# A change to a kernel

A Trainium2 kernel in raw Bass. Each change is traced through the code before it is run; then its result is given, and at the end why.

## The inputs

From the reference program:

~~~python
D_MODEL = 2048
BATCH = 1
SEQ = 256
DEPTH = 4
CHUNK = 64
Q_BLOCK = 128
N_MIXERS = 3
N_A = (DEPTH + 2) // 3
N_B = (DEPTH + 1) // 3
N_C = DEPTH // 3
PLE_DIM = 256
ROPE_THETA = 10000.0
EPS = 1e-6
DA_HEAD_DIM = 128
DA_V_DIM = 2 * DA_HEAD_DIM
DA_HEADS = D_MODEL // DA_V_DIM
DA_WIDTH = DA_HEADS * DA_V_DIM
MLA_NOPE = 128
MLA_ROPE = 64
MLA_V = 128
MLA_HEADS = D_MODEL // MLA_V
MLA_Q_RANK = 512
MLA_KV_RANK = 512
MLA_WIDTH = MLA_HEADS * MLA_V
LRU_WIDTH = D_MODEL
LRU_BLOCKS = 8
LRU_BLOCK = LRU_WIDTH // LRU_BLOCKS
CONV_WIDTH = 4
LRU_C = 8.0
F32 = jnp.float32
DEPTH_2 = 2
N_A_LAYERS = DEPTH_2 // 2
N_B_LAYERS = DEPTH_2 - N_A_LAYERS
SSD_EXPAND = 2
SSD_D_INNER = SSD_EXPAND * D_MODEL
SSD_HEAD_DIM = 64
SSD_N_HEADS = SSD_D_INNER // SSD_HEAD_DIM
SSD_N_GROUPS = 8
SSD_HEADS_PER_GROUP = SSD_N_HEADS // SSD_N_GROUPS
SSD_D_STATE = 128
SSD_CONV_W = 4
SSD_CHUNK = 256
SSD_BC_DIM = SSD_N_GROUPS * SSD_D_STATE
SSD_CONV_DIM = SSD_D_INNER + 2 * SSD_BC_DIM
def setup_inputs(seed=0):
    out = dict(first_inputs(seed))
    for name, value in second_inputs(seed + 1).items():
        if name != "x":
            out[name + "_2"] = value
    return out
def setup_inputs(seed=0):
    import zlib
    import numpy as np
    out = dict(_drawn_inputs(seed))
    spreads = {}
    factors = {'a_lambda_k1': 5.25,
     'a_lambda_q2': 3.025,
     'b_cq_norm': 8.0,
     'b_ckv_norm': 8.0,
     'b_q_nope_norm': 8.0,
     'b_q_rope_norm': 8.0,
     'b_k_nope_norm': 8.0,
     'b_k_rope_norm': 8.0,
     'c_b_a': 41.33,
     'c_b_x': 8.0,
     'ple_norm': 3.669,
     'ada_b_2': 8.0,
     'ln_g_2': 3.936,
     'ln_b_2': 4.018,
     'a_conv_b_2': 8.0,
     'a_D_2': 64.0,
     'a_norm_g_2': 26.151}
    for name, (base, spread) in spreads.items():
        noise = np.random.default_rng([zlib.crc32(name.encode()), seed]).standard_normal(out[name].shape)
        drawn = base * np.exp(spread * noise) if base else spread * noise
        out[name] = __import__('jax').numpy.asarray(drawn.astype(out[name].dtype))
    for name, factor in factors.items():
        out[name] = (out[name] * factor).astype(out[name].dtype)
    return out
~~~

## The kernel

This version passes the check below. Parts that the changes do not touch are left out, as marked.

~~~python
from contextlib import ExitStack, contextmanager
import math
import numpy as np
import concourse.bass as bass
from concourse import mybir
F32 = mybir.dt.float32
F32R = mybir.dt.float32r
I32 = mybir.dt.int32
ALU = mybir.AluOpType
ACT = mybir.ActivationFunctionType
AX = mybir.AxisListType
MUL, ADD, SUB, MAX, MIN = ALU.mult, ALU.add, ALU.subtract, ALU.max, ALU.min
P = 128
SEQ = 256
D = 2048
DT = D // P
DEPTH = 4
SLOT = 16
HALF = SLOT // 2 * P
RAW, SPLIT = 4, 2
A_HEADS = 8
B_PAIRS = 8
# ... lines 23 to 41 left out
NVEC = _at
# ... lines 43 to 46 left out
_at = 0
for _name, _n in CONST_PARTS:
# ... lines 49 to 54 stand in the diff
    def __init__(self, counts, who):
        self.k, self.i, self.per, self.bank = {}, None, {}, 0
        self.counts, self.who = counts, who
    def at(self, name, more=0):
        k = self.k.get(name, 0) + more
        n = self.per.get(name, 0)
        if self.i is None or n == 0:
            return max(k, 0)
        return self.i * n + k
    def next(self, name, n=1):
        self.k[name] = self.k.get(name, 0) + n
        return self.at(name)
# ... lines 67 to 71 left out
    def loop(self, eng, name, first, last):
        per = self.counts.get((self.who, name), {})
        start = dict(self.k)
        with eng.Fori(first, last) as i:
            self.i, self.per = i, per
            for n, v in per.items():
                self.k[n] = self.k.get(n, 0) - first * v
            inside = dict(self.k)
            yield i
            seen = {n: v - inside.get(n, 0) for n, v in self.k.items() if v != inside.get(n, 0)}
        self.i, self.per = None, {}
        assert seen == per, (self.who, name, seen)
        self.k = {n: start.get(n, 0) + (last - first) * seen.get(n, 0) for n in set(start) | set(seen)}
# ... lines 85 to 91 stand in the diff
    def sem(name):
        return ctx.enter_context(nc.semaphore(name))
    h = sb("h", [P, DT, SEQ])
    raw = [sb(f"w_raw{n}", [P, SLOT * P]) for n in range(RAW)]
    w_hi = [sb(f"w_hi{n}", [P, SLOT * P], F32R) for n in range(SPLIT)]
    w_lo = [sb(f"w_lo{n}", [P, SLOT * P], F32R) for n in range(SPLIT)]
    p_hi, p_lo = sb("p_hi", [P, DT, SEQ], F32R), sb("p_lo", [P, DT, SEQ], F32R)
    q_hi, q_lo = sb("q_hi", [P, DT, SEQ], F32R), sb("q_lo", [P, DT, SEQ], F32R)
    c_hi, c_lo = sb("c_hi", [P, 8, SEQ], F32R), sb("c_lo", [P, 8, SEQ], F32R)
    vec = sb("vec", [P, NVEC])
# ... lines 102 to 104 left out
    rstd = sb("rstd", [P, SEQ])
    acc = sb("acc", [P, SEQ])
    sq = sb("sq", [P, 2, SEQ])
    rsn = sb("rsn", [P, 3, SEQ])
# ... lines 109 to 115 left out
    def view(at, *shape):
        n = int(np.prod(shape))
        assert at + n <= scratch.shape[1], (at + n, scratch.shape)
        v = scratch[:, at:at + n]
        if len(shape) == 2:
            v = v.rearrange("p (a b) -> p a b", a=shape[0])
        if len(shape) == 3:
            v = v.rearrange("p (a b c) -> p a b c", a=shape[0], b=shape[1])
        return v
    G = [ctx.enter_context(nc.psum_tensor(f"g{n}", [P, 512], F32)) for n in range(2)]
    bN = ctx.enter_context(nc.psum_tensor("norm_bank", [P, 512], F32))
    bR = ctx.enter_context(nc.psum_tensor("rope_bank", [P, 512], F32))
    bT = ctx.enter_context(nc.psum_tensor("turn_bank", [P, 512], F32))
    bS = [ctx.enter_context(nc.psum_tensor(f"score_bank{n}", [P, 512], F32)) for n in range(2)]
    bO = ctx.enter_context(nc.psum_tensor("out_bank", [P, 512], F32))
    small_in = sem("small_in")
    h_in = sem("h_in")
    p_in = sem("p_in")
    landed = [sem(f"landed{n}") for n in range(RAW)]
    hi_ready, lo_ready = sem("hi_ready"), sem("lo_ready")
    half_used = sem("half_used")
    tile_done, tile_taken = sem("tile_done"), sem("tile_taken")
    x_hi, x_lo = sem("x_hi"), sem("x_lo")
    res_ready = sem("res_ready")
    squared, summed = sem("squared"), sem("summed")
    norm_summed, factor_ready = sem("norm_summed"), sem("factor_ready")
    rot_done, rot_read = sem("rot_done"), sem("rot_read")
    scaled, cos_done, roped = sem("scaled"), sem("cos_done"), sem("roped")
    turn_done, turn_read = sem("turn_done"), sem("turn_read")
    scored, score_read, maxed, exped = sem("scored"), sem("score_read"), sem("maxed"), sem("exped")
    weighted, mixed, mixed_read, y_ready = sem("weighted"), sem("mixed"), sem("mixed_read"), sem("y_ready")
# ... lines 147 to 153 stand in the diff
    soft_in, soft_out = sem("soft_in"), sem("soft_out")
    gates_in, gates_out, chain_in, chain_out = sem("gates_in"), sem("gates_out"), sem("chain_in"), sem("chain_out")
    gated, conv_done = sem("gated"), sem("conv_done")
    ada_in, ada_z, ada_out, mod_ready = sem("ada_in"), sem("ada_z"), sem("ada_out"), sem("mod_ready")
    swap_in, dt_ready, conved = sem("swap_in"), sem("dt_ready"), sem("conved")
    masked, rows_done, rows_read, decayed = sem("masked"), sem("rows_done"), sem("rows_read"), sem("decayed")
    m_ready, yd_done, s_y_ready, s_sq = sem("m_ready"), sem("yd_done"), sem("s_y_ready"), sem("s_sq")
    s_sum, cb_done, cb_read, gluon = sem("s_sum"), sem("cb_done"), sem("cb_read"), sem("gluon")
# ... lines 162 to 166 left out
    def K(name, n=None, rows=P):
        a = CON[name]
        w = dict(CONST_PARTS)[name] if n is None else n
        return con[0:rows, a:a + w]
# ... lines 171 to 173 left out
    at = 0
# ... lines 175 to 181 left out
    gz = view(at, 2, SEQ); at += 2 * SEQ
    zc = view(at, 2, SEQ); at += 2 * SEQ
# ... lines 184 to 193 stand in the diff
    bsk = view(7 * SEQ, 2, SEQ)
    b_pe = view(9 * SEQ, SEQ)
# ... lines 196 to 214 left out
    s_y = view(8 * SEQ, 4, SEQ)
# ... lines 216 to 234 left out
        c = Steps(counts, "sp")
# ... lines 236 to 252 left out
    def _(pe):
        c = Steps(counts, "pe")
        def slot():
            c.next("slot")
            pe.wait_ge(lo_ready, c.at("slot") * 2 + -1)
            return (c.k["slot"] - 1) % SPLIT
        def second_half():
            pe.wait_ge(lo_ready, c.at("slot") * 2)
        def tile(w, blocks, hi, lo, ks, fresh=False, arriving=0):
# ... lines 262 to 277 left out
        def norm(mats, srcs, need, value):
            pe.wait_ge(factor_ready, c.at("norm"))
            pe.wait_ge(need, value)
            for n, s in enumerate(srcs):
                last = pe.matmul(bN[:, 0:SEQ], mats, s, start=n == 0, stop=n == len(srcs) - 1)
            last.then_inc(norm_summed, 1)
            c.next("norm")
# ... lines 285 to 305 left out
        def square_tiles(hi, lo, arriving=0):
            w = slot()
            tile(w, range(SLOT), hi, lo, range(SLOT), arriving=arriving)
        def mod_slot(m, fresh=False):
# ... lines 310 to 324 left out
        def mod_columns():
            pe.wait_ge(tile_taken, c.at("tile"))
            g = G[c.bank]
            c.bank ^= 1
            for e in range(2):
# ... lines 330 to 351 stand in the diff
                    square_tiles(*y)
            gates(*x)
        def a_turn_weights():
            turn([sm[:, 0, 0:P], sm[:, 0, P:2 * P], sm[:, 0, 2 * P:3 * P]], weighted, c.next("weighted"))
        def a_mix():
            pe.wait_ge(turn_read, c.at("turn"))
            pe.wait_ge(y_ready, c.at("mixed"))
# ... lines 359 to 362 left out
                                 start=False, stop=True)
# ... lines 364 to 370 stand in the diff
                if first and j == 0:
# ... lines 372 to 396 left out
        def layer_a(x, y):
            hi, lo = x
# ... lines 399 to 409 stand in the diff
            c.bank = 0
            mod_slot(0, fresh=True)
# ... lines 412 to 460 left out
        def layer_b(x, y):
            hi, lo = x
            for n in range(9):
# ... lines 464 to 466 left out
                if n in (4, 8):
                    c.next("sq_head", 4)
                    norm(K("avg_512"), [b_csq[:, n - 4 + m] for m in range(4)], sq_head, c.k["sq_head"])
            norm(K("avg_64"), [bsq[:, 0]], sq_head, c.next("sq_head"))
            rotate(b_cs[:, 0], K("swap_64"))
# ... lines 472 to 486 stand in the diff
                if n == 0:
                    model_norm()
            with c.loop(pe, "c_in", 1, 3):
                for _ in range(4):
                    square_tiles(*x)
            for g in range(5):
                if g < 4:
                    w = slot()
                    pe.wait_ge(x_lo, c.next("x", 5 if g == 3 else 1))
                    for n in range(8):
                        k = 4 * (g % 2) + 2 * (n // 4)
# ... lines 498 to 505 stand in the diff
            pe.wait_ge(masked, c.next("rows"))
            pe.wait_ge(rows_read, c.at("rows", -1))
            ones = K("ones")
            pe.matmul(bR[:, 0:SEQ], ones[0:64], s_acm[0], start=True, stop=True)
            pe.matmul(bS[1][:, 0:SEQ], ones[64:P], s_acm[1], start=True, stop=True).then_inc(rows_done, 1)
# ... lines 511 to 598 left out
        def d_head(prev, first=False):
# ... lines 600 to 635 left out
        for layer in range(DEPTH):
# ... lines 637 to 646 left out
    def _(act):
        c = Steps(counts, "act")
        def link(ins):
            ins.then_inc(act_step, 1)
            act.wait_ge(act_step, c.next("act"))
# ... lines 652 to 654 left out
        def hi_ahead(half, ahead=2):
            k = c.k["slot"] + ahead - 1
            cols = slice(half * HALF, (half + 1) * HALF)
            if half == 0:
                act.wait_ge(landed[k % RAW], c.fours("slot", ahead - 1) * 16)
            act.activation(w_hi[k % SPLIT][:, cols], raw[k % RAW][:, cols], ACT.Copy).then_inc(hi_ready, 1)
# ... lines 661 to 665 left out
        def tick(tiles=1, read=False):
            c.next("slot")
            if tiles == 1:
                act.wait_ge(half_used, c.next("half"))
            else:
                act.wait_ge(tile_done, c.at("tile", (tiles + 1) // 2))
            hi_ahead(0)
            act.wait_ge(tile_done, c.next("tile", tiles))
            hi_ahead(1)
            if read:
                act.wait_ge(tile_taken, c.at("tile"))
        def tail(n, hi, gain, sem_, value, par):
            hold(sem_, value)
            act.activation(hi[:, n], h[:, n], ACT.Copy, scale=gain).then_inc(x_hi, 1)
            hold(summed, c.at("sum", -1))
            act.activation(sq[:, par], h[:, n], ACT.Square).then_inc(squared, 1)
            c.next("sum")
        def factor(dst, eps="eps_6"):
            act.wait_ge(factor_ready, c.at("norm"))
# ... lines 685 to 717 stand in the diff
                    tail(i * 4 + j, x[0], vec[:, bass.ds(i * 4 + (a + j), 1)], tile_taken, c.at("tile"), j % 2)
            factor(rstd[:])
            gates(y[0], VEC["norm_gain"] + (layer + 1) * DT, layer == DEPTH - 1)
        def turned(dst, src):
            act.wait_ge(turn_done, c.next("turn"))
# ... lines 723 to 737 left out
        def a_head(y, i, prev, first):
            for j in range(8):
# ... lines 740 to 744 left out
                if j in (1, 2, 3, 4):
                    factor(rsn[:, (j - 1) % 2])
                if j == 1 and prev:
                    turned(pt, bT[:, 0:384])
# ... lines 749 to 755 stand in the diff
                    turned(vtok[:, :, (j - 5) * P:(j - 4) * P], bT[:, 0:SEQ].rearrange("p (a b) -> p a b", a=2))
                if j in (6, 7):
                    sigmoid(zc[:, j - 6], clamped, c.next("clamped"))
                if j == 7:
                    a_softmax()
                if j % 2 == 0:
                    tick()
                if j in (3, 7):
                    c.next("tile")
# ... lines 765 to 777 stand in the diff
            act.activation(dst, src, ACT.Square).then_inc(sq_head, 1)
        def b_y_hi(y, i):
            hold(y_ready, c.next("y"))
            act.activation(y[0][:, bass.ds(i * 2, 2), :], b_yo.rearrange("p (a b) -> p a b", a=2), ACT.Copy).then_inc(x_hi, 1)
# ... lines 782 to 788 stand in the diff
                squares(bsq[:, n], bq[:, n])
            tick()
# ... lines 791 to 802 left out
            sigmoid(b_zc[:, 0], clamped, c.next("clamped"))
            if prev:
                b_y_hi(y, i - 1)
# ... lines 806 to 811 stand in the diff
                               accum_out=tiny[:, 8 + 2 * s:9 + 2 * s])
                last = act.activation(b_sm[:, s, P:384], b_sm[:, s, P:384], ACT.Exp, bias=tiny[:, 5 + 2 * s:6 + 2 * s],
                                      accum_out=tiny[:, 9 + 2 * s:10 + 2 * s])
            last.then_inc(exped, 1)
            c.next("tile")
        def layer_b(layer, x, y):
            for n in range(9):
# ... lines 819 to 826 left out
                else:
                    squares(bsq[:, 0], b_cs[:, 0])
                if n == 4:
                    factor(b_rq)
# ... lines 831 to 841 stand in the diff
        def softplus(e, u, w, l):
            act.wait_ge(soft_in, c.next("soft"))
            act.activation(e, u, ACT.Exp, scale=-1.0).then_inc(soft_out, 1)
# ... lines 845 to 866 left out
        def layer_c(layer, x, y):
# ... lines 868 to 876 left out
            for g in range(5):
# ... lines 878 to 884 left out
                for j in range(4):
# ... lines 886 to 892 left out
                    if g < 4 and j == 0:
# ... lines 894 to 903 stand in the diff
            act.activation(c_hi[:, 0:2], p_raw, ACT.Copy).then_inc(p_hi_ready, 1)
        def modulated(hi, at, norm=False):
            for i in range(4):
                for j in range(4):
# ... lines 908 to 910 left out
                    act.activation(hi[:, n], h[:, n], ACT.Identity, bias=mod[:, bass.ds(i * 4 + (at + j), 1)],
                                   scale=mod[:, bass.ds(i * 4 + (at + DT + j), 1)]).then_inc(x_hi, 1)
# ... lines 913 to 1019 left out
        for n, (sin, half) in enumerate(((sin_a, cos_a), (sin_b, cos_b))):
# ... lines 1021 to 1026 left out
        link(act.activation(b, b, ACT.Exp, scale=-1.0))
        link(act.activation(b, b, ACT.Ln, bias=1.0))
        act.activation(b, b, ACT.Exp, scale=-1.0).then_inc(ada_z, 1)
# ... lines 1030 to 1046 left out
        for layer in range(DEPTH):
# ... lines 1048 to 1057 left out
    def _(dve):
        c = Steps(counts, "dve")
        def link(ins):
            ins.then_inc(dve_step, 1)
            dve.wait_ge(dve_step, c.next("dve"))
        def lo_half(half, ahead=2):
            k = c.k["slot"] + ahead - 1
            cols = slice(half * HALF, (half + 1) * HALF)
            dve.wait_ge(hi_ready, c.at("slot", ahead) * 2 + (half - 1) if half == 0 else c.at("slot", ahead) * 2)
            dve.tensor_tensor(w_lo[k % SPLIT][:, cols], raw[k % RAW][:, cols], w_hi[k % SPLIT][:, cols], SUB).then_inc(lo_ready, 1)
        def begin():
            c.next("slot")
            lo_half(0)
        def take():
            dve.wait_ge(tile_done, c.next("tile"))
            g = G[c.bank][:, 0:SEQ]
            c.bank ^= 1
            return g
# ... lines 1076 to 1084 left out
        def mod_columns(i, at):
            two = lambda base: bass.ds(i * 4 + (base + at), 2)
            dve.tensor_tensor(mod[:, two(0)], take()[:, 0:2], vec[:, two(VEC["ada_b"])], ADD).then_inc(tile_taken, 1)
        def tail(n, x, gain):
            dve.wait_ge(x_hi, c.next("x"))
            dve.scalar_tensor_tensor(x[1][:, n], h[:, n], gain, x[0][:, n], MUL, SUB).then_inc(x_lo, 1)
        def factor():
# ... lines 1092 to 1128 stand in the diff
                for j in range(4):
                    n = i * 4 + j
                    begin()
                    g = take()
                    dve.tensor_tensor(h[:, n], g, h[:, n], ADD).then_inc(tile_taken, 1)
# ... lines 1134 to 1153 left out
        def a_finish(j):
            factor()
            for e in range(2):
                last = dve.tensor_tensor(gz[:, e], gz[:, e], rsn[:, 2], MUL)
            link(last)
            for e in range(2):
                last = dve.scalar_tensor_tensor(yo[:, e * SEQ:(e + 1) * SEQ], bO[:, e * SEQ:(e + 1) * SEQ],
                                                tiny[:, 16 + 2 * j + e:17 + 2 * j + e], gz[:, e], MUL, MUL)
            last.then_inc(y_ready, 1)
            dve.wait_ge(y_ready, c.next("y"))
# ... lines 1164 to 1167 left out
        def a_head(y, i, prev, first, jl):
            for j in range(8):
# ... lines 1170 to 1203 left out
                if j == 7:
# ... lines 1205 to 1212 left out
                    last.then_inc(maxed, 1)
                if j % 2 == 0:
                    mod_tick(j // 2)
                if j in (3, 7):
                    mod_columns(i, 64 * jl + j // 2 - 1)
# ... lines 1218 to 1230 stand in the diff
        def b_scale(buf, gain, fac):
            dve.scalar_tensor_tensor(buf, buf, gain, fac, MUL, MUL).then_inc(scaled, 1)
            c.next("scaled")
        def rope(dst, sin, other):
            dve.wait_ge(rot_done, c.next("rot"))
# ... lines 1236 to 1239 left out
        def b_finish():
# ... lines 1241 to 1244 left out
            dve.wait_ge(mixed, c.next("mixed"))
            dve.tensor_tensor(b_yo, bO[:], b_gz.rearrange("p a b -> p (a b)"), MUL).then_inc(y_ready, 1)
            dve.wait_ge(y_ready, c.next("y"))
        def b_y_lo(y, i):
# ... lines 1249 to 1255 stand in the diff
            for n in range(3):
                g = take()
                dve.wait_ge(weighted, c.at("exped"))
# ... lines 1259 to 1292 left out
            begin()
            g = take()
# ... lines 1295 to 1300 stand in the diff
            dve.wait_ge(score_read, c.at("scored"))
            for s in range(2):
                dve.tensor_reduce(tiny[:, 4 + 2 * s:5 + 2 * s], b_sm[:, s, 0:P], AX.X, MAX, negate=True)
                last = dve.tensor_reduce(tiny[:, 5 + 2 * s:6 + 2 * s], b_sm[:, s, P:384], AX.X, MAX, negate=True)
            last.then_inc(maxed, 1)
# ... lines 1306 to 1313 left out
        def layer_b(layer, x, y):
            for n in range(9):
# ... lines 1316 to 1321 left out
                if n < 8:
                    name = "b_cq_norm" if n < 4 else "b_ckv_norm"
                    dve.wait_ge(x_hi, c.next("x"))
                    dve.scalar_tensor_tensor(c_lo[:, n], b_cs[:, n % 2], V(name, n % 4), c_hi[:, n], MUL, SUB).then_inc(x_lo, 1)
                    dve.wait_ge(x_lo, c.at("x"))
            c.next("norm", 2)
            factor()
            b_scale(b_cs[:, 0], V("b_kr"), rsn[:, 0])
# ... lines 1330 to 1340 stand in the diff
            out_and_gates(layer, x, y)
        def softplus(z, e, u, w, l, out):
            dve.scalar_tensor_tensor(u, z, -1.0, z, MUL, MAX).then_inc(soft_in, 1)
            dve.wait_ge(soft_out, c.next("soft"))
            dve.tensor_scalar(u, e, 1.0, None, ADD).then_inc(soft_in, 1)
# ... lines 1346 to 1371 left out
        def layer_c(layer, x, y):
# ... lines 1373 to 1393 left out
            def finish(n):
                dve.wait_ge(sig_ready, c.next("sig"))
                link(dve.tensor_tensor(c_gz[:, n % 2], c_gz[:, n % 2], c_zc[:, n % 2], MUL))
                dve.tensor_tensor(c_gz[:, n % 2], c_gz[:, n % 2], xc[:, n], MUL).then_inc(gated, 1)
            def low(n):
                dve.wait_ge(x_hi, c.next("x"))
                dve.tensor_tensor(y[1][:, n], c_gz[:, n % 2], y[0][:, n], SUB).then_inc(x_lo, 1)
                dve.wait_ge(x_lo, c.at("x"))
# ... lines 1402 to 1406 left out
            for g in range(5):
                if g < 4:
                    c.next("slot")
                    for n in range(8):
                        t_ = take()
                        m = 2 * (n // 4) + n % 2
                        bias = V("c_b_x" if n % 4 > 1 else "c_b_a", 4 * g + m)
# ... lines 1414 to 1417 left out
                for j in range(4):
# ... lines 1419 to 1422 left out
                    else:
# ... lines 1424 to 1427 left out
                        t_ = take()
                        dve.tensor_tensor(c_gz[:, j % 2], t_, rstd[:], MUL).then_inc(tile_taken, 1)
# ... lines 1430 to 1435 stand in the diff
                        c_split(g + 1)
# ... lines 1437 to 1440 left out
                if g:
# ... lines 1442 to 1448 stand in the diff
        def split_p(layer):
            dve.wait_ge(p_hi_ready, c.next("p"))
            dve.tensor_tensor(c_lo[:, 0:2], p_raw, c_hi[:, 0:2], SUB).then_inc(p_ready, 1)
# ... lines 1452 to 1564 left out
                def low(j):
                    n = i * 4 + j
                    x1 = ln_c[:, j]
                    link(dve.tensor_scalar(x1, h[:, n], mod[:, bass.ds(i * 4 + (64 + j), 1)],
                                           mod[:, bass.ds(i * 4 + (48 + j), 1)], MUL, ADD))
                    dve.wait_ge(x_hi, c.next("x"))
                    dve.tensor_tensor(q_lo[:, n], x1, q_hi[:, n], SUB).then_inc(x_lo, 1)
                    if j == 3:
                        dve.wait_ge(x_lo, c.at("x"))
# ... lines 1574 to 1718 left out
        for n, layer in enumerate((0, 3)):
# ... lines 1720 to 1733 left out
        for layer in range(DEPTH):
# ... lines 1735 to 1746 left out
    def _(pool):
        c = Steps(counts, "pool")
        def add_squares(j, n_first):
            pool.wait_ge(squared, c.next("sq"))
            if n_first:
                pool.wait_ge(norm_summed, c.at("model_norm"))
                pool.tensor_copy(acc[:], sq[:, j % 2]).then_inc(summed, 1)
            else:
                pool.wait_ge(summed, c.at("sq", -1))
                pool.tensor_tensor(acc[:], acc[:], sq[:, j % 2], ADD).then_inc(summed, 1)
# ... lines 1757 to 1764 left out
        def clamp(dst, src):
            pool.wait_ge(tile_taken, c.at("tile"))
# ... lines 1767 to 1795 stand in the diff
                if j in (2, 3, 4, 5):
                    n = j - 2
                    pool.wait_ge(scaled, c.next("scaled"))
# ... lines 1799 to 1804 left out
        def layer_a(layer):
            c.next("norm")
            a_head(False)
# ... lines 1808 to 1817 stand in the diff
        def b_pair(prev):
            pool.wait_ge(scaled, c.next("scaled", 3))
            cosine(bq[:, 2])
            c.next("scaled", 2)
            for s in range(2):
                c.next("tile", 12 if s == 0 else 2)
                clamp(b_zc[:, s], b_gz[:, s])
            c.next("tile")
            c.next("turn", 3 if prev else 1)
        def layer_b(layer):
            c.next("norm")
            c.next("tile", 9)
            pool.wait_ge(scaled, c.next("scaled"))
            cosine(b_cs[:, 0])
            b_pair(False)
# ... lines 1833 to 1842 stand in the diff
            c.next("tile", DT - 4)
            for g in range(5):
                c.next("tile", 8 if 0 < g < 4 else 12 if g == 0 else 0)
# ... lines 1846 to 1854 stand in the diff
            pool.wait_ge(sig_ready, c.next("sig"))
            pool.tensor_tensor(buf, buf, s_zc[n % 2], MUL).then_inc(gluon, 1)
            c.next("gluon")
        def s_mask_rows(i, par, m):
            pool.wait_ge(rows_done, c.at("rows"))
# ... lines 1860 to 1911 left out
        def layer_d():
# ... lines 1913 to 1919 left out
            def s_gate():
# ... lines 1921 to 1923 left out
                pool.tensor_scalar(d_zc[:], d_gz[:], SIG_MIN, None, MAX).then_inc(clamped, 1)
                c.next("gluon")
                pool.wait_ge(sig_ready, c.next("sig"))
                pool.tensor_tensor(d_gz[:], d_gz[:], d_zc[:], MUL).then_inc(gluon, 1)
            head()
# ... lines 1929 to 1934 stand in the diff
            elif layer == 1:
# ... lines 1936 to 1949 left out
def _ple_slots(w_out, w_gate, w_proj):
    proj = _slots(_blocks(w_proj).reshape(-1, P, P))
    gate = _square_slots(w_gate)
    return [proj[0:1], _square_slots(w_out), gate[0:8], proj[1:2], gate[8:16]]
def _layout(i):
    slots = []
    ada = i["ada_w_2"].reshape(2, 2, 8, P, 24, SEQ).transpose(0, 4, 1, 3, 2, 5).reshape(96, P, SLOT * P)
    for layer in range(DEPTH):
        j = layer // 3
        if layer in (0, 3):
# ... lines 1960 to 2011 left out
    two = lambda v: np.concatenate([v, v])
# ... lines 2013 to 2117 left out
~~~

## The check

Each version is built for the chip and then run in the instruction-level simulator with its race detector on. The run must end, and the outputs must be finite and agree with the reference within bounds. A version can fail by a data race, a semaphore race, a deadlock, NaN or inf, wrong values, a read of memory that it has not written, or a refusal by the build. The simulator fills memory that was never written with NaN and refuses most reads of bytes that still belong to an earlier tile.

## Change 1, to the kernel above

~~~diff
--- before.py
+++ after.py
@@ -49,6 +49,43 @@
     CON[_name] = _at
     _at += _n
 NCON = _at
+PER_LOOP = {
+    ('sp', 'slots'): {'slot': 4},
+    ('pe', 'a_heads'): {'slot': 12, 'tile': 14, 'norm': 5, 'sq_head': 4, 'scaled': 4, 'rot': 4, 'turn': 3, 'roped': 4, 'score_read': 2, 'weighted': 1, 'mixed': 1, 'mixed_read': 1},
+    ('pe', 'outs'): {'tile': 4, 'slot': 4},
+    ('pe', 'gates'): {'tile': 4, 'slot': 4},
+    ('pe', 'b_pairs'): {'sq_head': 5, 'weighted': 1, 'score_read': 2, 'rot': 1, 'tile': 15, 'slot': 8, 'norm': 3, 'turn': 3, 'scaled': 5, 'roped': 1, 'mixed': 1},
+    ('pe', 'c_in'): {'tile': 4, 'slot': 4},
+    ('pe', 's_pairs'): {'tile': 36, 'slot': 28, 'norm': 2, 'turn': 8, 'x': 2, 'gluon': 20, 'cb': 2, 'rows': 8, 'yd': 8, 's_sum': 8},
+    ('pe', 'd_pairs'): {'weighted': 2, 'score_read': 6, 'tile': 20, 'mixed': 2, 'slot': 20, 'turn': 12},
+    ('pe', 'd_out'): {'tile': 8, 'slot': 4},
+    ('act', 'start'): {'sum': 4},
+    ('act', 'a_heads'): {'act': 9, 'slot': 12, 'norm': 5, 'half': 12, 'tile': 14, 'turn': 3, 'clamped': 2, 'sig': 2, 'maxed': 1, 'mixed': 1, 'y': 1},
+    ('act', 'outs'): {'tile': 4, 'sum': 4, 'half': 4, 'slot': 4},
+    ('act', 'gates'): {'half': 4, 'act': 8, 'clamped': 4, 'tile': 4, 'sum': 4, 'slot': 4, 'sig': 4, 'res': 4},
+    ('act', 'b_pairs'): {'tile': 15, 'y': 1, 'half': 6, 'act': 7, 'clamped': 2, 'slot': 8, 'norm': 3, 'maxed': 1, 'turn': 3, 'sig': 2},
+    ('act', 'c_in'): {'tile': 4, 'half': 4, 'slot': 4},
+    ('act', 'gates_last'): {'tile': 4, 'res': 4, 'half': 4, 'act': 8, 'clamped': 4, 'slot': 4, 'sig': 4},
+    ('act', 's_pairs'): {'tile': 36, 'y': 2, 'half': 20, 'act': 42, 'clamped': 20, 'slot': 28, 'norm': 2, 'sig': 20, 'rows': 8, 's_y': 8},
+    ('act', 'd_pairs'): {'tile': 20, 'y': 2, 'half': 20, 'act': 4, 'clamped': 2, 'slot': 20, 'maxed': 2, 'turn': 12, 'sig': 2},
+    ('act', 'd_out'): {'tile': 8, 'slot': 4},
+    ('dve', 'start'): {'x': 4},
+    ('dve', 'a_heads'): {'dve': 6, 'x': 1, 'slot': 12, 'tile': 14, 'norm': 5, 'scaled': 4, 'rot': 4, 'sig': 2, 'scored': 2, 'exped': 1, 'y': 1},
+    ('dve', 'outs'): {'tile': 4, 'x': 4, 'slot': 4},
+    ('dve', 'gates'): {'tile': 4, 'slot': 4, 'sig': 4, 'dve': 4, 'x': 4, 'res': 4},
+    ('dve', 'b_pairs'): {'exped': 1, 'tile': 15, 'scaled': 5, 'y': 1, 'dve': 2, 'scored': 2, 'x': 1, 'mixed': 1, 'rot': 1, 'slot': 8, 'norm': 3, 'sig': 2},
+    ('dve', 'c_in'): {'tile': 4, 'dve': 12, 'slot': 4},
+    ('dve', 'gates_last'): {'tile': 4, 'res': 4, 'dve': 4, 'slot': 4, 'sig': 4},
+    ('dve', 's_pairs'): {'tile': 36, 'y': 2, 'dve': 64, 'x': 2, 'slot': 28, 'norm': 2, 'turn': 8, 'glued': 20, 'gluon': 20, 'cb': 2, 'rows': 8, 'yd': 8},
+    ('dve', 'd_pairs'): {'exped': 2, 'tile': 20, 'y': 2, 'dve': 4, 'scored': 6, 'x': 2, 'mixed': 2, 'slot': 20, 'gluon': 2},
+    ('dve', 'd_out'): {'tile': 8, 'slot': 4},
+    ('pool', 'squares'): {'sq': 4},
+    ('pool', 'a_heads'): {'tile': 14, 'scaled': 4, 'sig': 2, 'turn': 3},
+    ('pool', 'b_pairs'): {'scaled': 5, 'turn': 3, 'sig': 2, 'tile': 15},
+    ('pool', 'gates_last'): {'sig': 4, 'tile': 4},
+    ('pool', 's_pairs'): {'norm': 2, 'sig': 20, 'gluon': 20, 'cb': 2, 'rows': 8, 'decayed': 8, 's_sq': 8},
+    ('pool', 'd_heads'): {'tile': 10, 'gluon': 1, 'sig': 1},
+}
 A_SLOTS = 8 * A_HEADS
 PLE_SLOTS = 1 + DT + 8 + 1 + 8
 class Steps:
@@ -85,7 +122,7 @@
 def program(nc, t, counts):
     ctx = ExitStack()
     with ctx:
-        _program(nc, ctx, t, counts)
+        _program(nc, ctx, t, PER_LOOP)
 def _program(nc, ctx, t, counts):
     def sb(name, shape, dt=F32):
         return ctx.enter_context(nc.sbuf_tensor(name, shape, dt))
@@ -147,7 +184,7 @@
     clamped, sig_ready = sem("clamped"), sem("sig_ready")
     trig_in, trig_out = sem("trig_in"), sem("trig_out")
     lam_in, lam_sum, lam_exp, lam_ready = sem("lam_in"), sem("lam_sum"), sem("lam_exp"), sem("lam_ready")
-    p_ready, p_hi_ready = sem("p_ready"), sem("p_hi_ready")
+    p_ready, p_hi_ready, proj_done = sem("p_ready"), sem("p_hi_ready"), sem("proj_done")
     sq_head = sem("sq_head")
     dve_step, act_step = sem("dve_step"), sem("act_step")
     act_passed, pool_passed = sem("act_passed"), sem("pool_passed")
@@ -184,10 +221,10 @@
     sm = view(at, 2, 384); at += 768
     pt = sm[:, 1]
     yo = view(at, 512); at += 512
-    proj = view(0, 8, SEQ)
     zg = view(8 * SEQ, 2, SEQ)
     sg = view(10 * SEQ, 2, SEQ)
-    p_raw = view(13 * SEQ, 2, SEQ)
+    p_raw = sq[:]
+    proj_banks = [[bS[0], bS[1], bR, bT], [bO, bS[0], bS[1], bR]]
     bq = view(0, 3, SEQ)
     bk = view(3 * SEQ, 2, SEQ)
     bv = view(5 * SEQ, 2, SEQ)
@@ -330,22 +367,39 @@
                 last = pe.matmul(g[:, e:e + 1], acc[0:2, e * P:(e + 1) * P], K("ones", 1, rows=2), start=True, stop=True)
             last.then_inc(tile_done, 1)
             c.next("tile")
-        def proj_slot(fresh=False):
-            w = slot()
-            pe.wait_ge(p_ready, c.at("p"))
-            for n in range(8):
-                tile(w, [2 * n, 2 * n + 1], c_hi, c_lo, [0, 1], fresh=fresh and n == 0)
+        def proj_half(half, w, tiles):
+            for n in tiles:
+                if n == 4:
+                    second_half()
+                g = proj_banks[half][n // 2][:, n % 2 * SEQ:(n % 2 + 1) * SEQ]
+                for k in range(2):
+                    wh, wl = [x[w][:, (2 * n + k) * P:(2 * n + k + 1) * P] for x in (w_hi, w_lo)]
+                    pe.matmul(g, wh, c_hi[:, k], start=k == 0, stop=False)
+                    pe.matmul(g, wh, c_lo[:, k], start=False, stop=False)
+                    last = pe.matmul(g, wl, c_hi[:, k], start=False, stop=k == 1)
+                if n == 3:
+                    last.then_inc(half_used, 1)
+            if n == 7:
+                last.then_inc(proj_done, 1)
         def gates(hi, lo):
             for n in range(8):
                 square_tiles(hi, lo, arriving=DT if n == 0 else 0)
                 if n == 0:
                     model_norm()
-            proj_slot()
+            w = slot()
+            pe.wait_ge(y_ready, c.at("mixed"))
+            proj_half(1, w, (0, 1))
+            for two in (2, 4, 6):
+                pe.wait_ge(res_ready, c.next("res", 2))
+                proj_half(1, w, (two, two + 1))
+            c.next("res", 10)
             with c.loop(pe, "gates", 0, 2):
                 for _ in range(4):
                     square_tiles(hi, lo)
-        def out_and_gates(y, x):
+        def out_and_gates(y, x, fresh=False):
             for n in range(4):
+                if n == 0 and fresh:
+                    pe.wait_ge(tile_taken, c.at("tile"))
                 square_tiles(*y, arriving=1 if n == 0 else 0)
             with c.loop(pe, "outs", 1, 4):
                 for _ in range(4):
@@ -364,7 +418,12 @@
             last.then_inc(mixed, 1)
             c.next("mixed")
         def a_norm_out():
-            norm(K("avg_256"), [yo[:, 0:SEQ], yo[:, SEQ:512]], mixed_read, c.next("mixed_read"))
+            pe.wait_ge(turn_read, c.at("turn"))
+            pe.wait_ge(mixed_read, c.next("mixed_read"))
+            for n in range(2):
+                last = pe.matmul(bT[:, 0:SEQ], K("avg_256"), yo[:, n * SEQ:(n + 1) * SEQ], start=n == 0, stop=n == 1)
+            last.then_inc(norm_summed, 1)
+            c.next("norm")
         def a_head(hi, lo, prev, first):
             for j in range(8):
                 square_tiles(hi, lo, arriving=DT if first and j == 0 else 0)
@@ -399,11 +458,16 @@
             a_head(hi, lo, False, True)
             with c.loop(pe, "a_heads", 1, A_HEADS):
                 a_head(hi, lo, True, False)
-            c.next("p")
-            proj_slot()
+            pe.wait_ge(p_ready, c.next("p"))
+            w = slot()
+            pe.wait_ge(score_read, c.at("score_read"))
+            pe.wait_ge(rot_read, c.at("rot"))
+            proj_half(0, w, range(6))
             a_turn_weights()
             a_mix()
             a_norm_out()
+            pe.wait_ge(factor_ready, c.at("norm"))
+            proj_half(0, w, (6, 7))
             c.next("x", A_HEADS)
             out_and_gates(y, x)
         def b_pair(hi, lo, prev):
@@ -472,15 +536,20 @@
             c.next("roped")
             pe.wait_ge(x_lo, c.next("x", 8))
             b_pair(hi, lo, False)
-            with c.loop(pe, "b_pairs", 1, B_PAIRS):
+            with c.loop(pe, "b_pairs", 1, B_PAIRS - 1):
                 b_pair(hi, lo, True)
+            b_pair(hi, lo, True)
             c.bank = 0
-            c.next("p")
-            proj_slot(fresh=True)
+            pe.wait_ge(p_ready, c.next("p"))
+            w = slot()
+            pe.wait_ge(score_read, c.at("score_read"))
+            proj_half(0, w, range(4))
             b_turn_weights()
             b_mix()
+            pe.wait_ge(turn_read, c.at("turn"))
+            proj_half(0, w, range(4, 8))
             c.next("x", B_PAIRS)
-            out_and_gates(y, x)
+            out_and_gates(y, x, fresh=True)
         def layer_c(x, y):
             for n in range(4):
                 square_tiles(*x, arriving=DT if n == 0 else 0)
@@ -498,8 +567,8 @@
                         tile(w, [2 * n, 2 * n + 1], c_hi, c_lo, [k, k + 1])
                 for _ in range(4):
                     square_tiles(*x)
-            c.next("p")
-            proj_slot()
+            pe.wait_ge(p_ready, c.next("p"))
+            proj_half(0, slot(), range(8))
             c.next("x", DT - 4)
             out_and_gates(y, x)
         def s_rows(m):
@@ -685,33 +754,42 @@
             act.wait_ge(norm_summed, c.next("norm"))
             link(act.activation(bN[:, SEQ:], bN[:, 0:SEQ], ACT.Ln, bias=K(eps)))
             act.activation(dst, bN[:, SEQ:], ACT.Exp, scale=-0.5).then_inc(factor_ready, 1)
+        def factor_out():
+            act.wait_ge(factor_ready, c.at("norm"))
+            act.wait_ge(norm_summed, c.next("norm"))
+            link(act.activation(bT[:, SEQ:], bT[:, 0:SEQ], ACT.Ln, bias=K("eps_6")))
+            act.activation(rsn[:, 2], bT[:, SEQ:], ACT.Exp, scale=-0.5).then_inc(factor_ready, 1)
         def sigmoid(buf, sem_, value):
             act.wait_ge(sem_, value)
             link(act.activation(buf, buf, ACT.Exp, scale=-1.0))
             link(act.activation(buf, buf, ACT.Ln, bias=1.0))
             act.activation(buf, buf, ACT.Exp, scale=-1.0).then_inc(sig_ready, 1)
             c.next("sig")
-        def p_slot(layer):
-            tick(8)
+        def p_slot():
+            c.next("slot")
+            act.wait_ge(half_used, c.next("half"))
+            hi_ahead(0)
+            act.wait_ge(proj_done, c.next("proj"))
+            hi_ahead(1)
         def gates(hi, gain_at, last):
             for half in range(2):
                 if half:
-                    tick(8)
-                with c.loop(act, "gates_last" if last else "gates", 0, 2) as i:
-                    def finish(j):
-                        if last:
-                            act.wait_ge(res_ready, c.next("res"))
-                        else:
-                            tail(i * 4 + (8 * half + j), hi, vec[:, bass.ds(i * 4 + (gain_at + 8 * half + j), 1)],
-                                 res_ready, c.next("res"), j % 2)
-                    for j in range(4):
-                        tick()
-                        sigmoid(zg[:, j % 2], clamped, c.next("clamped"))
-                        if j:
-                            finish(j - 1)
-                    finish(3)
+                    p_slot()
+                def finish(j):
+                    n = 8 * half + j
+                    if last:
+                        act.wait_ge(res_ready, c.next("res"))
+                    else:
+                        tail(n, hi, vec[:, gain_at + n:gain_at + n + 1], res_ready, c.next("res"), j % 2)
+                for j in range(8):
+                    tick()
+                    sigmoid(zg[:, j % 2], clamped, c.next("clamped"))
+                    if j:
+                        finish(j - 1)
+                finish(7)
         def out_and_gates(layer, x, y):
             a = VEC["ple_norm"] + layer * DT
+            act.wait_ge(p_ready, c.at("p"))
             with c.loop(act, "outs", 0, 4) as i:
                 for j in range(4):
                     tick()
@@ -749,7 +827,7 @@
                 if j == 2 and prev:
                     a_square_out()
                 if j == 3 and prev:
-                    factor(rsn[:, 2])
+                    factor_out()
                 if j == 4 and prev:
                     a_y_hi(y, i - 1)
                 if j in (5, 6):
@@ -765,13 +843,13 @@
         def layer_a(layer, x, y):
             factor(rstd[:])
             a_head(y, 0, False, True)
+            split_p(layer)
             with c.loop(act, "a_heads", 1, A_HEADS) as i:
                 a_head(y, i, True, False)
-            split_p(layer)
-            tick(8)
             turned(pt, bT[:, 0:384])
             a_square_out()
-            factor(rsn[:, 2])
+            factor_out()
+            p_slot()
             a_y_hi(y, A_HEADS - 1)
             out_and_gates(layer, x, y)
         def squares(dst, src):
@@ -782,7 +860,7 @@
         def b_turned():
             turned(b_sm[:, 0], bT[:, 0:384])
             turned(b_sm[:, 1], bR[:, 0:384])
-        def b_pair(y, i, prev):
+        def b_pair(y, i, prev, p_of=None):
             tick()
             tick(3, read=True)
             for n in range(3):
@@ -806,6 +884,8 @@
             tick()
             tick()
             sigmoid(b_zc[:, 1], clamped, c.next("clamped"))
+            if p_of is not None:
+                split_p(p_of)
             act.wait_ge(maxed, c.next("maxed"))
             for s in range(2):
                 act.activation(b_sm[:, s, 0:P], b_sm[:, s, 0:P], ACT.Exp, bias=tiny[:, 4 + 2 * s:5 + 2 * s],
@@ -831,11 +911,11 @@
             factor(b_rkv)
             factor(rsn[:, 0])
             b_pair(y, 0, False)
-            with c.loop(act, "b_pairs", 1, B_PAIRS) as i:
+            with c.loop(act, "b_pairs", 1, B_PAIRS - 1) as i:
                 b_pair(y, i, True)
-            split_p(layer)
-            tick(8)
+            b_pair(y, B_PAIRS - 1, True, layer)
             b_turned()
+            p_slot()
             b_y_hi(y, B_PAIRS - 1)
             c.next("mixed", B_PAIRS)
             out_and_gates(layer, x, y)
@@ -894,10 +974,11 @@
                         c_decay()
                     if g < 4 and j == 1:
                         c_scale()
+                    if g == 4 and j == 0:
+                        split_p(layer)
                 if g:
                     y_high(4 * g - 1)
-            split_p(layer)
-            tick(8)
+            p_slot()
             out_and_gates(layer, x, y)
         def split_p(layer):
             act.wait_ge(p_in, 16 * (c.next("p")))
@@ -1092,37 +1173,35 @@
             dve.wait_ge(factor_ready, c.next("norm"))
         def p_slot():
             c.next("slot")
-            for n in range(8):
-                g = take()
-                dve.tensor_copy(proj[:, n], g).then_inc(tile_taken, 1)
             lo_half(0)
             lo_half(1)
         def gates(x, gain_at, last):
             for half in range(2):
                 if half:
                     p_slot()
-                with c.loop(dve, "gates_last" if last else "gates", 0, 2) as i:
-                    def finish(j):
-                        n = i * 4 + (8 * half + j)
-                        dve.wait_ge(sig_ready, c.next("sig"))
-                        link(dve.tensor_tensor(sg[:, j % 2], zg[:, j % 2], proj[:, i * 4 + j], MUL))
-                        dve.tensor_tensor(h[:, n], h[:, n], sg[:, j % 2], ADD).then_inc(res_ready, 1)
-                        dve.wait_ge(res_ready, c.next("res"))
-                    def low(j):
-                        if not last:
-                            tail(i * 4 + (8 * half + j), x, vec[:, bass.ds(i * 4 + (gain_at + 8 * half + j), 1)])
-                    for j in range(4):
-                        begin()
-                        g = take()
-                        dve.tensor_tensor(zg[:, j % 2], g, rstd[:], MUL).then_inc(tile_taken, 1)
-                        lo_half(1)
-                        if j > 0:
-                            finish(j - 1)
-                        if j > 1:
-                            low(j - 2)
-                    finish(3)
-                    low(2)
-                    low(3)
+                def finish(j):
+                    n = 8 * half + j
+                    proj = proj_banks[half][j // 2][:, j % 2 * SEQ:(j % 2 + 1) * SEQ]
+                    dve.wait_ge(sig_ready, c.next("sig"))
+                    link(dve.tensor_tensor(sg[:, j % 2], zg[:, j % 2], proj, MUL))
+                    dve.tensor_tensor(h[:, n], h[:, n], sg[:, j % 2], ADD).then_inc(res_ready, 1)
+                    dve.wait_ge(res_ready, c.next("res"))
+                def low(j):
+                    n = 8 * half + j
+                    if not last:
+                        tail(n, x, vec[:, gain_at + n:gain_at + n + 1])
+                for j in range(8):
+                    begin()
+                    g = take()
+                    dve.tensor_tensor(zg[:, j % 2], g, rstd[:], MUL).then_inc(tile_taken, 1)
+                    lo_half(1)
+                    if j > 0:
+                        finish(j - 1)
+                    if j > 1:
+                        low(j - 2)
+                finish(7)
+                low(6)
+                low(7)
         def out_and_gates(layer, x, y):
             a = VEC["ple_norm"] + layer * DT
             with c.loop(dve, "outs", 0, 4) as i:
@@ -1218,13 +1297,13 @@
         def layer_a(layer, x, y):
             jl = 0 if layer == 0 else 1
             a_head(y, 0, False, True, jl)
+            split_p(layer)
             with c.loop(dve, "a_heads", 1, A_HEADS) as i:
                 a_head(y, i, True, False, jl)
-            split_p(layer)
             a_silu(1)
             a_weigh(jl)
+            a_finish(jl)
             p_slot()
-            a_finish(jl)
             a_y_lo(y, A_HEADS - 1)
             c.next("mixed", A_HEADS)
             out_and_gates(layer, x, y)
@@ -1249,7 +1328,7 @@
             dve.wait_ge(x_hi, c.next("x"))
             y2 = bass.ds(i * 2, 2)
             dve.tensor_tensor(y[1][:, y2, :], b_yo.rearrange("p (a b) -> p a b", a=2), y[0][:, y2, :], SUB).then_inc(x_lo, 1)
-        def b_pair(y, i, prev):
+        def b_pair(y, i, prev, p_of=None):
             c.bank = 0
             mod_tick(0)
             c.next("slot")
@@ -1295,6 +1374,8 @@
             dve.tensor_tensor(b_gz[:, 1], g, rstd[:], MUL).then_inc(tile_taken, 1)
             mod_columns(i, 34)
             lo_half(1)
+            if p_of is not None:
+                split_p(p_of)
             for s in range(2):
                 dve.wait_ge(scored, c.next("scored"))
                 dve.scalar_tensor_tensor(b_sm[:, s], bS[s][:, 0:384], 192 ** -0.5, K("mask"), MUL, ADD).then_inc(score_read, 1)
@@ -1330,11 +1411,11 @@
             rope(b_kpe, sin_b[:], b_t2)
             dve.wait_ge(roped, c.at("rot"))
             b_pair(y, 0, False)
-            with c.loop(dve, "b_pairs", 1, B_PAIRS) as i:
+            with c.loop(dve, "b_pairs", 1, B_PAIRS - 1) as i:
                 b_pair(y, i, True)
+            b_pair(y, B_PAIRS - 1, True, layer)
             b_weigh()
             c.bank = 0
-            split_p(layer)
             p_slot()
             b_finish()
             b_y_lo(y, B_PAIRS - 1)
@@ -1430,6 +1511,8 @@
                         lo_half(1)
                         if j:
                             finish(n - 1)
+                    if g == 4 and j == 0:
+                        split_p(layer)
                     if g < 4 and j == 0:
                         c_exponent(g)
                     if g < 3 and j == 0:
@@ -1442,7 +1525,6 @@
                     finish(4 * g - 1)
                     low(4 * g - 2)
                     low(4 * g - 1)
-            split_p(layer)
             dve.wait_ge(x_lo, c.at("x"))
             p_slot()
             out_and_gates(layer, x, y)
@@ -1767,29 +1849,26 @@
             pool.sem_inc(pool_passed, 1)
             pool.tensor_scalar(dst, src, SIG_MIN, None, MAX).then_inc(clamped, 1)
             c.next("sig")
+        def load_p(layer):
+            pool.wait_ge(summed, c.at("sq"))
+            pool.dma_start(p_raw, t["p"][layer]).then_inc(p_in, 16)
         def gates(last):
             for half in range(2):
-                if half:
-                    c.next("tile", 8)
-                if last:
-                    with c.loop(pool, "gates_last", 0, 2):
-                        for j in range(4):
-                            c.next("tile")
-                            clamp(zg[:, j % 2], zg[:, j % 2])
-                    continue
-                for q in range(2):
-                    for j in range(4):
-                        c.next("tile")
-                        clamp(zg[:, j % 2], zg[:, j % 2])
-                        if j:
-                            add_squares(j - 1, half == 0 and q == 0 and j == 1)
-                    add_squares(3, False)
+                for j in range(8):
+                    c.next("tile")
+                    clamp(zg[:, j % 2], zg[:, j % 2])
+                    if j and not last:
+                        add_squares(j - 1, half == 0 and j == 1)
+                if not last:
+                    add_squares(7, False)
         def out_and_gates(layer):
             sixteen_squares(c.k["norm"])
             c.next("tile", DT)
             c.next("norm")
             c.k["model_norm"] = c.k["norm"]
             gates(layer == DEPTH - 1)
+            if layer < DEPTH - 1:
+                load_p(layer + 1)
         def a_head(prev):
             for j in range(8):
                 c.next("tile")
@@ -1808,10 +1887,7 @@
             with c.loop(pool, "a_heads", 1, A_HEADS):
                 a_head(True)
             c.next("norm", 5 * A_HEADS)
-            pool.wait_ge(turn_read, c.at("turn"))
             c.next("turn")
-            pool.dma_start(p_raw, t["p"][layer]).then_inc(p_in, 16)
-            c.next("tile", 8)
             out_and_gates(layer)
         def cosine(src):
             pool.tensor_tensor(b_t2, src, cos_b[:], MUL).then_inc(cos_done, 1)
@@ -1833,10 +1909,7 @@
             with c.loop(pool, "b_pairs", 1, B_PAIRS):
                 b_pair(True)
             c.next("norm", 3 + 3 * B_PAIRS)
-            pool.wait_ge(turn_read, c.at("turn"))
             c.next("turn", 2)
-            pool.dma_start(p_raw, t["p"][layer]).then_inc(p_in, 16)
-            c.next("tile", 8)
             out_and_gates(layer)
         def layer_c(layer):
             c.next("norm")
@@ -1846,9 +1919,6 @@
                 for j in range(4 if g else 0):
                     c.next("tile")
                     clamp(c_zc[:, j % 2], c_gz[:, j % 2])
-            pool.wait_ge(gated, DT)
-            pool.dma_start(p_raw, t["p"][layer]).then_inc(p_in, 16)
-            c.next("tile", 8)
             out_and_gates(layer)
         def s_silu(n):
             buf = s_bc[n] if n < 2 else s_xv[n % 2] if n < 6 else s_z[:, n - 6]
@@ -1929,6 +1999,7 @@
             with c.loop(pool, "d_heads", 1, DIL_HEADS):
                 head()
         sixteen_squares(0)
+        load_p(0)
         for layer in range(DEPTH):
             if layer in (0, 3):
                 layer_a(layer)
~~~

### Trace

1. Hunks in order:
 - `PER_LOOP` becomes a fixed table of loop counts; `_program` receives it.
 - A new semaphore `proj_done`. `p_raw` moves from scratch to `sq[:]`; SBUF `proj` becomes `proj_banks` over bS, bR, bT, bO.
 - PE: `proj_half` replaces `proj_slot`; `gates` waits on `y_ready` and `res_ready`; `a_norm_out` moves to bT; the ends of layers A, B and C change.
 - ACT: `factor_out`, `p_slot`, unrolled `gates`, earlier `split_p`, a peeled last `b_pair`.
 - DVE: projection copies are removed, `gates` is unrolled, `split_p` moves, `a_finish` goes before `p_slot`.
 - Pool: `load_p`, unrolled `gates`, three DMAs and their waits removed, eight tiles dropped per half.

2. Does the table agree with the code? `assert seen == per` would stop the build. ACT `a_heads`: five factors link once each and two sigmoids twice, so act = 9; twelve ticks give slot 12 and half 12, plus tile at j = 3 and 7 gives 14. All match. ACT `b_pairs`: 3 + 4 = 7 links, matches. PE `gates` keeps four tiles per trip; the `res` steps lie outside the loop. Unused keys are harmless. The remaining rows depend partly on left-out lines.

3. `p_raw = sq[:]` has shape [P, 2, SEQ], as the old view did. Who writes and reads sq around the load? `load_p` does `pool.wait_ge(summed, c.at("sq"))`; each sum followed `squared`, so every ACT write and Pool read has ended. The load for layer 0 follows `sixteen_squares(0)`; later loads follow `add_squares(7, False)`. ACT reads after `p_in` in `split_p`; DVE reads after `p_hi_ready`. The next visible sq writer is the `outs` tail, now behind `act.wait_ge(p_ready, c.at("p"))`, and `p_ready` is attached to the DVE read. Whether layer A's head squares use sq is in left-out lines; nothing printed says so.

4. Is `c_hi[:, 0:2]` free at the earlier splits? Layer B fills all eight entries. In the last pair, ACT splits after `sigmoid(b_zc[:, 1], ...)`, which follows the last gate tile, issued after the projections reading c_hi. The Trainium skill states that matmuls complete in program order, so those reads have ended. DVE writes c_lo after `take()` of the same tile. In layer C the split stands at g == 4, where `if g < 4` stops the c_hi tiles and a later tile has completed. In layer A it follows head 0; the old projection reads ended at `proj_done`. Ada operands cannot sit in c_hi, since layer B overwrites it before its mod slots run.

5. Half 0 banks: n = 0..7 gives bS0, bS0, bS1, bS1, bR, bR, bT, bT. Layer A waits `score_read` and `rot_read`, writes n = 0..5, then turns into bT, mixes into bO, and norms in bT. Tiles 6 and 7 wait `factor_ready` at the new norm count, after ACT's last bT access. Layer B writes only bS0 and bS1 before its turns into bT and bR, then waits `turn_read` for n = 4..7. Layer C's x arrivals require the previous gates' residuals. Two column groups in one bank are sequential, so the second `start` cannot disturb an open sum.

6. Half 1 banks: bO, bO, bS0, bS0, bS1, bS1, bR, bR. Can PE overwrite half 0 before DVE reads it? n = 2, 3 wait two residuals (half 0 n = 0, 1 in bS0); n = 4, 5 wait four (bS1); n = 6, 7 wait six (bR). bT is not reused. The step adds 2+2+2+10 = 16, one layer's residuals. bO waits `y_ready` at `mixed`; each mix has one DVE `y_ready`. These waits also prevent a PE write colliding with DVE's read of the same bank.

7. Does DVE read half 1 after it is written? `finish(0)` follows its `take()`, whose `tile_done` comes from a matmul issued after n = 7. ACT also waited `proj_done` before the second weight half. The operand is one PSUM input with one SBUF input, which is legal for VectorE.

8. `a_norm_out` drops the `factor_ready` wait. Could bT be overwritten while ACT uses it? Before it, `turn_read` covers the weight copy. After it, ACT runs j = 3's `factor_out` before j = 4's factor; PE's next `norm` waits `factor_ready` through the out norm, and V turns are consumed only at j = 5, 6. bN itself is not touched by the out norm. The exact PE placement within a head is left out. Ln writes bT columns 256 to 511 and `link` holds Exp.

9. Weight halves: n = 3 uses block columns below 8P, so `half_used` is correct; n = 4 calls `second_half()`; n = 7 increments `proj_done`. ACT consumes one half and one proj per slot, two slots per layer. DVE's `lo_half` follows `hi_ready`, which follows those releases. n = 3 and n = 7 occur once in every split of the range.

10. Is there a wait cycle? Layer A: PE gives `half_used`, turns, mixes and norms; ACT runs `turned`, square and `factor_out` before `p_slot`; DVE weighs and finishes before `p_slot`; `proj_done` needs only the factor. Layer B: ACT runs `b_turned()` before waiting on projection, and DVE has run `b_weigh()`. In `gates`, residuals through eight finish before DVE's half 1 slot, so PE's thresholds 2, 4, 6 are met. In the peeled pair DVE gives the gate's `tile_taken` and `lo_half(1)` before waiting `p_hi_ready`. No cycle appears.

11. Tile parity: removing eight tiles preserves bank parity. Layer B resets to bank 0 after an odd fifteen-tile pair; `fresh=True` replaces the removed wait with `tile_taken` at the full count. All engines, Pool included, drop the same eights.

12. Unrolled `gates`: zg[:, 0] at j = 2 is rewritten after `finish(0)` at j = 1; at the half boundary `finish(7)` has ended. Pool adds j = 0..7 with the same parity as ACT, and initialises acc only at half 0, j == 1. Pool's removed turn and `gated` waits protected the old scratch `p_raw`, no longer used.

13. No failure follows from the printed lines. The riskiest new access is half 1 overwriting half 0 banks, closed by `pe.wait_ge(res_ready, c.next("res", 2))`; next is sq as landing space, closed by the `p_ready` wait. Residual doubt rests on left-out users of sq. The forecast is a pass.

Verdict before the run: it passes the check (chance of passing: 77 in 100).

### Result

The version passed the check. It also gave the right result on a Trainium2 chip.

## Why change 1 passed

A near version deadlocked:

~~~text
DeadlockException: Deadlock detected!
simulate(): machine quiescent with 10 timeline(s) still parked — deadlock:
  Core 0: DVE waits for ACT, ACT waits for DVE.
  The program has branches, so an instruction said to be still to come may never run.
  Core 0: DVE is stuck at I-23586 (TensorTensor, kernel.py:1149): hi_ready (Sem107) is 238 and must be >= 239. ACT I-17910 (Activation, kernel.py:729) adds 1 on each pass of its loop, and ACT is stuck in that loop at I-18067; 473 more instructions would add to it.
[cut]
~~~

From that version to this one:

~~~diff
--- before.py
+++ after.py
@@ -776,17 +776,16 @@
                 if half:
                     p_slot()
-                with c.loop(act, "gates_last" if last else "gates", 0, 2) as i:
-                    def finish(j):
-                        if last:
-                            act.wait_ge(res_ready, c.next("res"))
-                        else:
-                            tail(i * 4 + (8 * half + j), hi, vec[:, bass.ds(i * 4 + (gain_at + 8 * half + j), 1)],
-                                 res_ready, c.next("res"), j % 2)
-                    for j in range(4):
-                        tick()
-                        sigmoid(zg[:, j % 2], clamped, c.next("clamped"))
-                        if j:
-                            finish(j - 1)
-                    finish(3)
+                def finish(j):
+                    n = 8 * half + j
+                    if last:
+                        act.wait_ge(res_ready, c.next("res"))
+                    else:
+                        tail(n, hi, vec[:, gain_at + n:gain_at + n + 1], res_ready, c.next("res"), j % 2)
+                for j in range(8):
+                    tick()
+                    sigmoid(zg[:, j % 2], clamped, c.next("clamped"))
+                    if j:
+                        finish(j - 1)
+                finish(7)
         def out_and_gates(layer, x, y):
             a = VEC["ple_norm"] + layer * DT
@@ -1856,17 +1855,11 @@
         def gates(last):
             for half in range(2):
-                if last:
-                    with c.loop(pool, "gates_last", 0, 2):
-                        for j in range(4):
-                            c.next("tile")
-                            clamp(zg[:, j % 2], zg[:, j % 2])
-                    continue
-                for q in range(2):
-                    for j in range(4):
-                        c.next("tile")
-                        clamp(zg[:, j % 2], zg[:, j % 2])
-                        if j:
-                            add_squares(j - 1, half == 0 and q == 0 and j == 1)
-                    add_squares(3, False)
+                for j in range(8):
+                    c.next("tile")
+                    clamp(zg[:, j % 2], zg[:, j % 2])
+                    if j and not last:
+                        add_squares(j - 1, half == 0 and j == 1)
+                if not last:
+                    add_squares(7, False)
         def out_and_gates(layer):
             sixteen_squares(c.k["norm"])
~~~

The easiest place to break is the unrolled `gates`, where three engines must keep one order around each residual. DVE now runs j = 0..7 and does `finish(j - 1)` only after `begin()`, `take()` and `lo_half(1)` of tile j, so residual 3 comes after tile 4's weight split.

In the near version ACT still ran four-tile trips ending with `finish(3)`. That waits `res_ready` for residual 3 before tile 4's `tick()` issues the `hi_ahead` that DVE needs. The message says this: DVE stuck on `hi_ready` at 238, needing 239, ACT stuck in its loop. 239 = 2·120 − 1 is a `lo_half(0)` at slot 118. Layer 0 has 96 head slots, 16 out slots and one projection slot (113), so tile 4 of half 0 is slot 118. The ACT line is likely the `res_ready` wait; the message does not name it.

Here ACT does `tick()` and `sigmoid` for j, then `finish(j - 1)`, matching DVE. Pool changes with it: ACT's sigmoid for tile 4 now precedes the square of tile 3, so an `add_squares(3, False)` before the clamp of tile 4 would close an ACT–Pool cycle (not run). The old kernel was safe because DVE also ended its trips of four with `finish(3)`. The rule, from the code and message: no engine may wait for a result that another issues only after work the first has yet to give.

The trace in hindsight. The forecast was right. Step 10 decided the deadlock question, but only for the projection slots, the thresholds 2, 4 and 6 and the split in the peeled pair. It never ran ACT, DVE and Pool through tiles 3 and 4, and step 12 checked only parity and buffer reuse there, so the order that the near version broke was not closed. Step 6 does close bank reuse: 2+2+2+10 = 16. Steps 2, 3 and 8 rest partly on left-out lines, as does the remark in step 4 about the ada operands. The pass shows no detected race in the simulator over `sq`, step 3's open doubt, and the chip gave the right result on its run.

To carry over. When a loop that delays one stage by a tile is unrolled or lengthened on one engine, walk the old trip boundary on every engine that shares its semaphores: each must issue the next tile's inputs before waiting for the delayed result, where the engine that gives that result needs those inputs first.
